# A change to a kernel

A Trainium2 kernel in Tile. Each change is traced through the code before it is run; then its result is given, and at the end why.

## The inputs

From the reference program:

~~~python
D_MODEL = 1024
BATCH = 1
SEQ = 512
DEPTH = 1
DEC_BATCH = 8
DEC_SEQ = 1
PAST_LEN = 2048
PAGE_SIZE = 128
N_HEADS = 16
HEAD_DIM = D_MODEL // N_HEADS
N_KV_HEADS = 4
GROUP = N_HEADS // N_KV_HEADS
KV_W = N_KV_HEADS * HEAD_DIM
D_CONV = D_MODEL
CONV_WIDTH = 31
D_FF = 4 * D_MODEL
CMP_STRIDE = 16
CMP_LEN = 2 * CMP_STRIDE
SLC_BLOCK = 64
SLC_RATIO = SLC_BLOCK // CMP_STRIDE
N_SEL = 16
WINDOW = 512
NSA_Q_BLOCK = 16
EPS = 1e-6
IN_SIZES = (2 * D_CONV, N_HEADS * HEAD_DIM) + (KV_W,) * 6 + (3 * N_HEADS, D_MODEL, D_MODEL)
IN_OFFSETS = tuple(int(v) for v in np.cumsum(IN_SIZES)[:-1])
D_IN = sum(IN_SIZES)
F32 = jnp.float32
kernel_name = "hybrid_conformer_nsa_decode_step"
~~~

The reference program's inputs, by name, type and shape:

~~~text
x_prompt: float32 [1, 512, 1024]
x_sample: float32 [8, 1, 1024]
cache_cmp_kv: float32 [1, 160, 128, 2, 4, 64]
cache_slc_kv: float32 [1, 160, 128, 2, 4, 64]
state_win_kv: float32 [1, 8, 512, 2, 4, 64]
state_conv: float32 [1, 8, 30, 1024]
page_table: int32 [8, 16]
ln1_g: float32 [1, 1024]
w_in: float32 [1, 1024, 6704]
cmp_pos: float32 [1, 32, 2, 64]
cmp_w: float32 [1, 32, 2]
cmp_w1: float32 [1, 2, 64, 64]
cmp_w2: float32 [1, 2, 64, 64]
conv_w: float32 [1, 31, 1024]
conv_b: float32 [1, 1024]
conv_ln_g: float32 [1, 1024]
conv_ln_b: float32 [1, 1024]
w_conv_pw: float32 [1, 1024, 1024]
w_out: float32 [1, 1024, 1024]
ln2_g: float32 [1, 1024]
w_up: float32 [1, 1024, 4096]
w_down: float32 [1, 4096, 1024]
lnf_g: float32 [1024]
~~~

## The kernel

This version passes the check below. Parts that the changes do not touch are left out, as marked.

~~~python
from contextlib import ExitStack, nullcontext
import numpy as np
import concourse.bass as bass
import concourse.tile as tile
from concourse import mybir
from concourse.bass import ds
from concourse._compat import with_exitstack
F32 = mybir.dt.float32
F32R = mybir.dt.float32r
I32 = mybir.dt.int32
AF = mybir.ActivationFunctionType
OP = mybir.AluOpType
AX = mybir.AxisListType
PSUM = bass.MemoryType.PSUM
P = 128
NP_ = 512
NB = 8
T = NP_ + NB
HT = T - 2 * P
HS = (slice(0, 2 * P), slice(2 * P, T))
D = 1024
KD = D // P
NH = 16
NKV = 4
HD = 64
CW = 31
FF = 4096
EPS = 1e-6
FILL = 3000
TL_S = True
KTS_B, SG_B, U1, Y1, UP1 = 4, 6, 2, 2, 2
SC_D = (0, 1)
PS1 = {"pss": 2, "pst": 2, "pso": 1, "psp": 1}
PS2 = {"psx": 4, "psy": 2}
PS3 = {"psd": 4, "pst": 4}
PP_B, DH_B, TQ_B, PT_B, BM_B = 4, 2, 1, 3, 1
SORDER = (8, 9, 0, 1, 2, 3, 4, 5, 6, 7)
LOW2 = lambda nc: nc.vector
CG_B, QK_B, NPB = 4, 1, 2
CONV_D = (0, 1, 2, 3, 4, 5, 6, 7)
CONV_S, W_V2 = (), 20
PT_A = (0, 1)
RT_E = lambda nc: nc.gpsimd
PRI_C, PRI_S, PRI_V, W_V = 2000, 500, 300, 40
GF_E = lambda nc: nc.gpsimd
PARTS = ((0, 4), (4, 7), (7, 8))
PRI_H, PRI_U, CV1 = 200, 0, 8
WR_B, RT_B, VT_B = 3, 5, 1
DUP_E = lambda nc: nc.scalar
PFIRST, MRG = True, True
U_AT, V_AT = 175, 191
U_EARLY = (48, 72, 0, 0)
POOL_P, PROJ_D = True, False
W_P, W_D, W_S, W_D2, W_C, W_U = 50, 70, 130, 12, 64, 12
WIN_E = lambda nc: nc.gpsimd
BIG = 1e30
FLOOR = 1e25
QS = -(HD ** -0.5)
C_U = 0
C_Q = 2048
C_KC, C_VC, C_KS, C_VS, C_KW, C_VW = (3072 + 256 * i for i in range(6))
C_NG = 4608
C_GC = 4656
C_GA = 5680
def shape_constants():
    f = np.float32
    c = {}
    c["ident"] = np.eye(P, dtype=f)
    p = np.arange(P)
    dist = p[:, None] + 384 - np.arange(512)[None, :]
    c["dbase"] = np.where(dist >= 0, dist, BIG).astype(f)
    t = (np.arange(4)[:, None] * P + p[None, :]).T
    dist = t[:, :, None] - (16 * np.arange(32) + 31)[None, None, :]
# ... lines 74 to 89 left out
    c["scb"] = np.tile(scb, (4, 1)).astype(f)
# ... lines 91 to 99 left out
    c["lt"] = np.broadcast_to((n[None, :] < n[:, None]).astype(f), (32, 30, 30)).copy()
    c["iof"] = np.concatenate([(p % 8 * 4)[:, None] + np.arange(4)[None, :], p[:, None] // 8 == np.arange(16)[None, :],
                               (p % 32 * 2)[:, None] + np.arange(2)[None, :], p[:, None] // 32 == np.arange(4)[None, :],
                               (p[:, None, None] // 64 == np.arange(2)[None, :, None]).repeat(16, 2).reshape(P, 32)
# ... lines 104 to 110 left out
def hybrid_layer(ctx: ExitStack, tc: tile.TileContext, I, C, O):
    nc = tc.nc
    (o_yp, o_ys, o_cmp_p, o_cmp_s, o_slc_p, o_slc_s, o_win_p, o_win_s, o_conv_p, o_conv_s) = O
    w_in = I["w_in"][0]
    w_pw = I["w_conv_pw"][0]
    w_out = I["w_out"][0]
    w_up = I["w_up"][0]
    w_down = I["w_down"][0]
    xp = I["x_prompt"][0]
    xs = I["x_sample"].rearrange("b s d -> (b s) d")
    state_win = I["state_win_kv"][0].rearrange("b l j h d -> b l (j h d)")
    state_conv = I["state_conv"][0]
    kv_tok = lambda a: a[0, 0].rearrange("(t p) j h d -> p t j h d", p=P)
    act, dve, pool, pe = nc.scalar, nc.vector, nc.gpsimd, nc.tensor
    def f32(ap):
        return ap.bitcast(F32)
    def area(name, bufs=1, side="left"):
        st = ExitStack()
        return st, st.enter_context(tc.tile_pool(name=name, bufs=bufs, side=side, reuse_waits="tile"))
    consts = ctx.enter_context(tc.tile_pool(name="consts", bufs=1))
# ... lines 131 to 136 left out
    PS = {}
    def phase(key, name, bufs):
        st = ctx.enter_context(ExitStack())
        pool_ = st.enter_context(tc.tile_pool(name=name, bufs=1, space=PSUM, reuse_waits="tile"))
        for tag, n in bufs.items():
            PS[tag] = pool_, n
        PS[key] = st
    def pstile(shape, name, tag):
        pool_, n = PS[tag]
        return pool_.tile(shape, F32, name=name, tag=tag, bufs=n)
    def psd(name="psd"):
        return pstile([P, HT], name, "psd")
    def pss(shape, name="pss"):
        return pstile(shape, name, "pss")
    def pst(shape, name="pst"):
        return pstile(shape, name, "pst")
    def psj(shape, name="psj"):
        return pstile(shape, name, "psd" if PROJ_D else "pst")
    def psp(shape, name="psp"):
        return pstile(shape, name, "psp")
    def pso(shape, name="pso"):
        return pstile(shape, name, "pso")
    def psx(shape, name="psx"):
        return pstile(shape, name, "psx")
    def psy(shape, name="psy"):
        return pstile(shape, name, "psy")
    phase("d", "psd", {"psd": 2})
    phase("x", "ps1", PS1)
    def const(shape, name, dt=F32):
        return consts.tile(shape, dt, name=name)
    def hold(shape, name, dt=F32):
        return keep.tile(shape, dt, name=name)
    ini, init = area("init")
    def once(shape, name, dt=F32):
        return init.tile(shape, dt, name=name)
    def bcast(ap, n):
        return bass.AP(tensor=ap.tensor, offset=ap.offset, ap=[[0, P], [1, n]])
    def newton(r, v, tmp):
        dve.tensor_mul(tmp, r, r)
        dve.tensor_mul(tmp, tmp, v)
        dve.tensor_scalar(tmp, tmp, -0.5, 1.5, op0=OP.mult, op1=OP.add)
        dve.tensor_mul(r, r, tmp)
    xts = []
    for j in range(4):
        xt = once([P, D], f"xt{j}")
        nc.sync.dma_start(xt, xp[P * j:P * j + P])
        xts.append(xt)
    xt = once([P, D], "xt4")
    nc.sync.dma_start(xt[:NB], xs)
    xts.append(xt)
    ident = const([P, P], "ident")
    nc.scalar.dma_start(ident, C["ident"])
    g1b = once([P, D], "g1b")
    nc.scalar.dma_start(g1b, bcast(I["ln1_g"], D))
    sqs = [once([P, D], f"sq{j}") for j in range(2)]
    ones = const([P, P], "ones")
    pool.memset(ones, 1.0 / D)
    pti = once([P, NB, 16], "pti", I32)
    nc.scalar.dma_start(pti.rearrange("p b a -> p (b a)"), bcast(I["page_table"], 16 * NB))
    iof = once([P, 59], "iof")
    nc.scalar.dma_start(iof, C["iof"])
    ptf = once([P, NB], "ptf")
    pta = once([P, NB, 16], "pta")
    gix = const([P, NB, 4], "gix", I32)
    ptc = once([P, NB, 4], "ptc")
    gic = ckp.tile([P, NB, 4, 2], I32, name="gic")
    gib = const([P, 4], "gib", I32)
    pm = once([P, 192], "pm")
    wq = once([P, 2, 8], "wq")
    wqb = once([P, 2], "wqb")
    wpa = ckp.tile([P, 4, 2, 32], F32, name="wpa")
    wpb = ckp.tile([P, 2, P], F32, name="wpb")
    vr = once([40, P], "vr")
    wc = const([P, 32, 2], "wc")
    wp = once([32, 2], "wp")
    pos2 = once([32, 2, 2, HD], "pos2")
    w1bd = ckp.tile([P, 2, P], F32, name="w1bd")
    w2r = once([P, 2, P], "w2r")
    pool.memset(w1bd, 0.0)
    pool.memset(w2r, 0.0)
    w2bd = ckp.tile([P, 2, P], F32, name="w2bd")
    cwr = once([CW, D], "cwr")
    slope = plp.tile([P, NH], F32, name="slope")
    dbase = plp.tile([P, 512], F32, name="dbase")
    dcmp = plp.tile([P, 4, 32], F32, name="dcmp")
    vT = const([P, 40], "vT")
    g2v, cbv, lgv, lbv, g1v = (vT[:, 8 * i:8 * i + 8] for i in range(5))
    half_ln = const([P, 16], "half_ln")
    cwT = const([P, KD, CW], "cwT")
    pev = const([P, 2], "pev")
    def small_loads():
        nc.sync.dma_start(wc, bcast(I["cmp_w"], 64).rearrange("p (w j) -> p w j", j=2))
        nc.sync.dma_start(wp, I["cmp_w"][0])
        nc.sync.dma_start(pm, C["pm"])
        cw_ = I["cmp_w"]
        for s in range(2):
            nc.sync.dma_start(wq[:, s], bass.AP(tensor=cw_.tensor, offset=cw_.offset + 32 * s, ap=[[0, 32], [8, 4], [1, 8]]))
        nc.sync.dma_start(wqb, bass.AP(tensor=cw_.tensor, offset=cw_.offset + 32, ap=[[0, 8], [2, 16], [1, 2]]))
        for r in range(2):
            nc.sync.dma_start(pos2[:, :, r], I["cmp_pos"][0])
        for s in range(2):
            nc.sync.dma_start(w1bd[64 * s:64 * s + 64, :, 64 * s:64 * s + 64], I["cmp_w1"][0].rearrange("j d e -> d j e"))
            nc.sync.dma_start(w2r[64 * s:64 * s + 64, :, 64 * s:64 * s + 64], I["cmp_w2"][0].rearrange("j e f -> e j f"))
        nc.sync.dma_start(slope, C["slope"])
        nc.sync.dma_start(dbase, C["dbase"])
        nc.sync.dma_start(dcmp, C["dcmp"])
        for i, n in enumerate(("ln2_g", "conv_b", "conv_ln_g", "conv_ln_b", "ln1_g")):
            nc.sync.dma_start(vr[8 * i:8 * i + 8], I[n][0].rearrange("(k p) -> k p", p=P))
        nc.sync.dma_start(cwr, I["conv_w"][0])
    def small_prep():
        for i in range(8):
            a = wpa[:, i // 2, i % 2]
            with after(last):
                dve.tensor_scalar(a, pm[:, :32], wq[:, 0, i:i + 1], None, op0=OP.mult)
            dve.scalar_tensor_tensor(a, pm[:, 32:64], wq[:, 1, i:i + 1], a, op0=OP.mult, op1=OP.add)
        for j in range(2):
            with after(last):
                dve.tensor_scalar(wpb[:, j], pm[:, 64:], wqb[:, j:j + 1], None, op0=OP.mult)
        pool.tensor_scalar(w2bd, w2r, 0.5, 1.0, op0=OP.mult, op1=OP.mult)
        ps = pst([P, 2])
        for j in range(2):
            pe.matmul(ps[:, j:j + 1], pos2[:, j].rearrange("p r d -> p (r d)"), wp[:, j:j + 1], start=True, stop=True)
        dve.tensor_copy(pev, ps)
        ps = pst([P, 40])
        pe.transpose(ps, vr, ident[:40, :40])
        act.copy(vT, ps)
        dve.tensor_scalar(half_ln, vT[:, 16:32], 0.5, None, op0=OP.mult)
        ps = pst([P, KD, 32])
        for k in range(KD):
            pe.transpose(ps[:, k, :CW], cwr[:, P * k:P * k + P], ident[:CW, :CW])
        dve.tensor_copy(cwT, ps[:, :, :CW])
    cache_c = I["cache_cmp_kv"][0].rearrange("a (j r) k h d -> (a j) (r k h d)", r=2)
    cache_s = I["cache_slc_kv"][0].rearrange("a (j q r) k h d -> (a j q) (r k h d)", j=8, q=4)
    cache_b = I["cache_cmp_kv"][0].rearrange("a r k h d -> (a r) (k h d)")
    def gather(cache, ix, g):
        pool.indirect_dma_start(out=g.rearrange("p r f -> p (r f)"), out_offset=None, in_=cache,
                                in_offset=bass.IndirectOffsetOnAxis(ap=ix, axis=0))
    rs = once([P, 3, 5], "rs")
    ss = once([P, 5], "ss")
    dve.memset(ss, 1.0)
    act.activation(rs[:, 2], ss, AF.Sqrt)
    def norm1():
        def squares(j):
            n = P if j < 4 else NB
            sq = sqs[int(j == 1)]
            if j == 1:
                dve.scalar_tensor_tensor(sq[:n], xts[j][:n], 1.0, xts[j][:n], op0=OP.mult, op1=OP.mult,
                                         accum_out=ss[:n, j:j + 1])
            else:
                act.activation(sq[:n], xts[j][:n], AF.Square, accum_out=ss[:n, j:j + 1])
        def stats(c):
            dve.tensor_scalar(rs[:, 1, c], ss[:, c], 1.0 / D, EPS, op0=OP.mult, op1=OP.add)
            act.activation(rs[:, 0, c], rs[:, 1, c], AF.Sqrt)
            dve.reciprocal(rs[:, 0, c], rs[:, 0, c])
            newton(rs[:, 0, c], rs[:, 1, c], rs[:, 2, c])
        def scale(j):
            n = P if j < 4 else NB
            dve.scalar_tensor_tensor(xts[j][:n], xts[j][:n], rs[:n, 0, j:j + 1], g1b[:n], op0=OP.mult, op1=OP.mult)
        def turn(j):
            n = P if j < 4 else NB
            for kk in range(2):
                ps = pst([P, 4, P])
                for k in range(4):
                    c = (4 * kk + k) * P
                    pe.transpose(ps[:, k, :n], xts[j][:n, c:c + P], ident[:n, :n])
                oh = hH[:, 4 * kk:4 * kk + 4, P * j:P * j + n]
                act.copy(oh, ps[:, :, :n])
                last = dve.tensor_sub(hL[:, 4 * kk:4 * kk + 4, P * j:P * j + n], ps[:, :, :n], f32(oh))
            return last
        squares(0)
        squares(1)
        stats(slice(0, 2))
        squares(2)
        scale(0)
        scale(1)
        squares(3)
        squares(4)
        turn(0)
        stats(slice(2, 5))
        turn(1)
        scale(2)
        scale(3)
        turn(2)
        scale(4)
        turn(3)
        last = turn(4)
        pt4 = pta.rearrange("p b (i a) -> p (b i) a", a=4)
        dve.tensor_tensor(pt4, pti.rearrange("p b (i a) -> p (b i) a", a=4), iof[:, None, 22:26].to_broadcast([P, 4 * NB, 4]),
                          op=OP.mult)
        dve.tensor_reduce(ptc.rearrange("p b i -> p (b i)"), pt4, axis=AX.X, op=OP.add)
        for rh in range(2):
            dve.tensor_scalar(gic[:, :, :, rh], ptc, 64.0, iof[:, 20 + rh:21 + rh], op0=OP.mult, op1=OP.add)
        pt2 = pta.rearrange("p (t u) a -> p t (u a)", u=2)
        dve.tensor_tensor(pt2, pti.rearrange("p (t u) a -> p t (u a)", u=2), iof[:, None, 26:58].to_broadcast([P, 4, 32]), op=OP.mult)
        dve.tensor_reduce(ptf[:, :4], pt2, axis=AX.X, op=OP.add)
        dve.tensor_scalar(gib, ptf[:, :4], 128.0, iof[:, 58:59], op0=OP.mult, op1=OP.add)
        dve.tensor_tensor(pta, pti, iof[:, None, 4:20].to_broadcast([P, NB, 16]), op=OP.mult)
        dve.tensor_reduce(ptf, pta, axis=AX.X, op=OP.add)
        for b in range(NB):
            dve.scalar_tensor_tensor(gix[:, b], ptf[:, b:b + 1].to_broadcast([P, 4]), 32.0, iof[:, :4], op0=OP.mult, op1=OP.add)
        return last
    hH = hp.tile([P, KD, T], F32R, name="hH", tag="H")
    hL = hp.tile([P, KD, T], F32R, name="hL", tag="L")
    early = {}
    LOW = [pool]
    RAW = [wts, WR_B]
    def wfetch(w, pieces, r0=0):
        raws = []
        for h in range(2):
            raw = RAW[0].tile([P, KD // 2, P], F32, name="wraw", tag="raw", bufs=RAW[1])
            o = 0
            for c, n in pieces:
                r = r0 + D // 2 * h
                nc.sync.dma_start(raw[:, :, o:o + n], w[r:r + D // 2, c:c + n].rearrange("(k p) c -> p k c", p=P))
                o += n
            raws.append(raw)
        return raws
    def wload(w, pieces, r0=0, low=None):
        raws = early.pop(pieces[0][0], None) or wfetch(w, pieces, r0)
        o = sum(n for c, n in pieces)
        wh = wts.tile([P, KD, P], F32R, name="wh")
        wl = wts.tile([P, KD, P], F32R, name="wl")
        for h, raw in enumerate(raws):
            a, b = wh[:, KD // 2 * h:KD // 2 * h + KD // 2, :o], wl[:, KD // 2 * h:KD // 2 * h + KD // 2, :o]
            act.copy(a, raw[:, :, :o])
            (low or LOW[0]).tensor_tensor(b, raw[:, :, :o], f32(a), op=OP.subtract)
        return wh, wl
    def after(ins):
        return tc.issue_after(ins.ins) if ins else nullcontext()
    def dense(wh, wl, aH, aL, evac, n=P, ins=None, halves=(0, 1)):
        for hf in halves:
            c = HS[hf]
            ps = psd()[:, :c.stop - c.start]
            for k in range(KD):
                with after(ins):
                    pe.matmul(ps[:n], wh[:, k, :n], aH[:, k, c], start=(k == 0), stop=False)
                pe.matmul(ps[:n], wh[:, k, :n], aL[:, k, c], start=False, stop=False)
                pe.matmul(ps[:n], wl[:, k, :n], aH[:, k, c], start=False, stop=(k == KD - 1))
            evac(hf, c, ps)
    def pcols(hf):
        return 2 * P * hf, 2 * P
    Qz = hold([P, 2, NB, 32], "Qz")
    pool.memset(Qz, 0.0)
    KX = hold([P, 2, 16], "KX")
    news = hold([P, 2, 256], "news")
    gtok = ckp.tile([P, 4, 48], F32, name="gtok")
# ... lines 383 to 385 left out
    ckD = plp.tile([P, NKV, 2, 32], F32R, name="ckD")
    VcD = plp.tile([32, NKV, HD], F32, name="VcD")
    compK = ckp.tile([P, 2, NB, P], F32, name="compK")
    compV = ckp.tile([P, NB, 256], F32, name="compV")
# ... lines 390 to 392 left out
    def temp(name):
        return temps.tile([P, T], F32, name=name, tag="temp")
    QC, KV, built = {}, {}, set()
    def cmp_kv(ap):
        kvc = attnT[:, 4:]
        kvs = ap.tile([P, 4, NB], F32, name="kvs")
        for f in range(4):
            wh, wl = wload(w_in, [((C_KC, C_VC)[f // 2] + P * (f % 2), P)])
            def ev(hf, c, ps):
                p0, n = pcols(hf)
                act.copy(kvc[:, f, p0:p0 + n], ps[:, :n])
                if hf == 1:
                    dve.tensor_copy(kvs[:, f], ps[:, n:])
            dense(wh, wl, hH, hL, ev)
            yield
        for t in range(5):
            n = P if t < 4 else NB
            ps = psj([P, 4, P])
            for f in range(4):
                pe.transpose(ps[:n, f, :], kvc[:, f, P * t:P * t + P] if t < 4 else kvs[:, f], ident)
            tok = temp("tok")[:, :NP_]
            act.copy(tok[:n], ps[:n].rearrange("p f c -> p (f c)"))
# ... lines 415 to 419 left out
        pa_ = ap.tile([P, 512], F32, name="pf", tag="a")
# ... lines 421 to 436 left out
        for j in range(2):
            pe.matmul(ps[:, j], w1bd[:, j], pf[:, 0, j].rearrange("p h c -> p (h c)"), start=True, stop=True)
        act.activation(hid, ps, AF.Tanh, scale=0.5)
        dve.scalar_tensor_tensor(hid, hid, 1.0, ps, op0=OP.add, op1=OP.mult)
        ps = psj([P, 2, 32])
# ... lines 442 to 453 left out
    def ngates():
        wh, wl = wload(w_in, [(C_NG, 48)])
        ngT = temp("ngT")
        def ev(hf, c, ps):
            act.activation(ngT[:48, c], ps[:48], AF.Tanh, scale=0.5)
        dense(wh, wl, hH, hL, ev, n=48)
        dve.tensor_scalar(ngT[:48], ngT[:48], 0.5, 0.5, op0=OP.mult, op1=OP.add)
        ps = psj([P, 4, 48])
        for t in range(4):
            pe.transpose(ps[:, t], ngT[:48, P * t:P * t + P], ident[:48, :48])
        act.copy(gtok, ps)
        for r in range(3):
# ... lines 466 to 471 left out
    def project(g):
# ... lines 473 to 478 left out
        for t in range(2):
            wh, wl = wload(w_in, [(C_Q + 256 * g + P * t, P)])
            def ev(hf, c, ps):
                act.activation(qc[:, t, c], ps, AF.Copy, scale=QS)
                if hf == 1:
                    for s in range(2):
                        act.copy(Qz[64 * s_:64 * s_ + 64, half, :, 4 * g + 2 * t + s], qc[64 * s:64 * s + 64, t, NP_:])
            dense(wh, wl, hH, hL, ev)
            yield
        for j in range(2):
            wh, wl = wload(w_in, [((C_KS, C_VS)[j] + 64 * g, 64), ((C_KW, C_VW)[j] + 64 * g, 64)])
            if j == 1:
                kt = temp("kt")
# ... lines 492 to 497 left out
            for t in range(4):
                pe.transpose(ps[:, t], kt[:, P * t:P * t + P], ident)
            tok = vtok if j == 1 else temp("tok")[:, :NP_].rearrange("p (t r d) -> p t r d", t=4, r=2)
            act.copy(tok.rearrange("p t r d -> p t (r d)"), ps)
            for r, o in enumerate((o_slc_p, o_win_p)):
                nc.sync.dma_start(kv_tok(o)[:, :, j, g], tok[:, :, r])
            ps = psj([NB, P])
            pe.transpose(ps, kt[:, NP_:], ident)
            for r in range(2):
                dve.tensor_copy(news[32 * j:32 * j + NB, r, 64 * g:64 * g + 64], ps[:, 64 * r:64 * r + 64])
# ... lines 508 to 510 left out
    RT, HP, HV = {}, [], []
    def build_q(g, pr, ap):
        qc = QC[g]
        t = RT[g, "q", pr] = ap.tile([P, 2, NP_], F32R, name="rt", bufs=RT_B)
        for e in range(2):
            a, o = 64 * e, 64 - 64 * e
            act.copy(t[a:a + 64, e], qc[a:a + 64, pr, :NP_])
            RT_E(nc).tensor_tensor(t[o:o + 64, e], qc[a:a + 64, pr, :NP_], f32(t[a:a + 64, e]), op=OP.subtract)
        if pr == 1:
            built.add(g)
    def build_k(g, r, ap):
        kv = KV[g]
        t = RT[g, "k", r] = ap.tile([P, 2, NP_], F32R, name="rt", bufs=RT_B)
        a, o = 64 * r, 64 - 64 * r
        act.copy(t[a:a + 64, 0], kv[a:a + 64, 0, :NP_])
        dve.tensor_sub(t[a:a + 64, 1], kv[a:a + 64, 0, :NP_], f32(t[a:a + 64, 0]))
        DUP_E(nc).dma_start(f32(t[o:o + 64]), f32(t[a:a + 64]))
    def build_v(g, ap):
        vt = RT[g, "v"] = ap.tile([P, 4, 2, HD], F32, name="vt", bufs=VT_B)
        act.copy(vt, KV[g][:, 1, :NP_].rearrange("p (t r d) -> p t r d", t=4, r=2))
    def attend(g, ap):
# ... lines 532 to 543 left out
        for pr in range(2):
            hs = (2 * pr, 2 * pr + 1)
            dhs, dcs = [], []
            for hh in hs:
                h = 4 * g + hh
                dh = ap.tile([P, 512], F32, name="dh", bufs=DH_B)
                dc = ap.tile([P, 4, 32], F32, name="dc", bufs=2)
                pool.tensor_scalar(dh, dbase, slope[:, h:h + 1], 1.0, op0=OP.mult, op1=OP.mult)
                pool.tensor_scalar(dc, dcmp, slope[:, h:h + 1], 1.0, op0=OP.mult, op1=OP.mult)
                dhs.append(dh)
                dcs.append(dc)
            po = pso([P, 512])
            rq, vt = RT[g, "q", pr], RT[g, "v"]
            for r in (0, 1, -1):
# ... lines 558 to 560 left out
                st = ap.tile([P, 3, 2, 4], F32, name="st", bufs=3)
                for e, hh in enumerate(hs):
                    if r < 0:
                        pc = ap.tile([P, 4, 32], F32, name="pc", bufs=2)
                        psc = pss([P, 4, 32])
                        phs.append([pc[:, i] for i in range(4)])
                    else:
                        pp = ap.tile([P, 1280], F32, name="pp", bufs=PP_B)
                        phs.append([pp[:, 64 * i * (i + 1):64 * (i + 1) * (i + 2)] for i in range(4)])
                    for i in range(4):
                        nk = P * (i + 1)
# ... lines 572 to 575 left out
                        for l in range(2):
                            k = ckD[:, g, l] if r < 0 else RT[g, "k", r][:, l, :nk]
                            hpe = pe.matmul(ps, q, k, start=(l == 0), stop=(l == 1))
                        HP.append(hpe)
                        bias = dcs[e][:, i] if r < 0 else dhs[e][:, 384 - P * i:512]
                        ph = phs[e][i]
                        HV.append(dve.tensor_tensor_reduce(out=ph, in0=ps, in1=bias, scale=1.0, scalar=FLOOR, op0=OP.add,
                                                           op1=OP.min, accum_out=st[:, 0, e, i:i + 1]))
                        act.activation(ph, ph, AF.Exp, scale=-1.0, bias=st[:, 0, e, i:i + 1], accum_out=st[:, 1, e, i:i + 1])
                        if r >= 0:
                            yield
# ... lines 587 to 599 left out
                c = 16 * (r + 1) + 4 * g + 2 * pr
                for es in ((slice(0, 2),) if MRG else (slice(0, 1), slice(1, 2))):
                    dve.tensor_scalar(sm[:, es], sm[:, es], 1e-30, None, op0=OP.max)
                    dve.reciprocal(rr[:, es], sm[:, es])
# ... lines 604 to 611 left out
                for js in ((0,), (1,), (2, 3)) if r >= 0 else ((0,),):
                    n = P if r >= 0 else 32
                    pts = []
                    for e in range(2):
                        ps = pst([P, 512])
                        off, o = {}, 0
                        for j in js:
                            off[j] = o
                            for i in range(j, 4):
                                pe.transpose(ps[:n, o:o + P], phs[e][i][:, P * j:P * j + n], ident)
                                o += P
                        pt = ap.tile([P, 512], F32, name="pt", bufs=PT_B)
                        (act.copy if e in PT_A else dve.tensor_copy)(pt[:n, :o], ps[:n, :o])
                        pts.append(pt)
                    for j in js:
                        v = vt[:, j, r] if r >= 0 else VcD[:, g]
# ... lines 628 to 633 left out
    def pool_cache(pp):
        ps_ = psp if POOL_P else pst
        for b in range(NB):
            po = psp([P, 2, 256])
            if b % 2 == 0:
                bd = pp.tile([P, 1, 512], F32, name="bd")
                gather(cache_b, gib[:, b // 2:b // 2 + 1], bd)
            for rh in range(2):
                gs = []
                for i in range(4):
                    g = pp.tile([P, 2, 512], F32, name="cg", bufs=CG_B)
                    gather(cache_c, gic[:, b, i, rh:rh + 1], g)
                    gs.append(g)
                for r in range(2):
                    for j in range(2):
# ... lines 649 to 651 left out
                yield
            h = slice(64 * (b % 2), 64 * (b % 2) + 64)
            for j in range(2):
                pe.matmul(po[:, j], wpb[h, j], bd[h, 0, 256 * j:256 * j + 256], start=False, stop=True, skip_group_check=True)
            acc = pp.tile([P, 512], F32, name="acc", tag="a")
            act.copy(acc, po.rearrange("p j f -> p (j f)"))
            ps = ps_([P, 4, P])
            for f in range(4):
                pe.transpose(ps[:, f], acc[:, P * f:P * f + P], ident)
            pl = pp.tile([P, 2, 256], F32, name="pl", tag="a")
            for j in range(2):
                act.activation(pl[:, j], ps[:, 2 * j:2 * j + 2].rearrange("p f c -> p (f c)"), AF.Identity, bias=pev[:, j:j + 1])
            yield
            for j in range(2):
                ps = ps_([P, 256])
                pe.matmul(ps, w1bd[:, j], pl[:, j], start=True, stop=True)
                hid = pp.tile([P, 256], F32, name="hidc", bufs=1)
                act.activation(hid, ps, AF.Tanh, scale=0.5)
                dve.scalar_tensor_tensor(hid, hid, 1.0, ps, op0=OP.add, op1=OP.mult)
                ps = ps_([P, 2, P])
# ... lines 672 to 679 left out
    def sample_cmp(bp, msk, oC):
        bt = lambda shape, name: bp.tile(shape, F32, name=name)
# ... lines 682 to 697 left out
        for u in range(2):
            dve.tensor_tensor_reduce(out=pc[:, u], in0=ps[:, u], in1=scb, scale=1.0, scalar=FLOOR, op0=OP.add, op1=OP.min,
                                     accum_out=sv[:, u, 0:1])
            act.activation(pc[:, u], pc[:, u], AF.Exp, scale=-1.0, bias=sv[:, u, 0:1], accum_out=sv[:, u, 1:2])
# ... lines 702 to 744 left out
    class Sample:
        def __init__(self, sp, gp, msk, oC):
            self.sp, self.gp, self.msk, self.oC = sp, gp, msk, oC
            t = lambda sh, n, p=sp: p.tile(sh, F32, name=n)
            self.acc = t([P, NB + 2, 256], "sacc")
            self.st = t([P, 2, NB + 2], "sst")
            self.sn = t([32, 2, NB], "snew")
            for n, sh, p in (("sb_slc", [P, 4, P], gp), ("sb_win", [P, 4, P], gp), ("sel", [P, 32], sp), ("selw", [P, 4, 32], sp)):
                setattr(self, n, p.tile(sh, F32, name=n, tag="bm", bufs=BM_B) if n == "sb_win" else t(sh, n, p))
                nc.sync.dma_start(getattr(self, n), C[n])
        def first(self):
            ps = psx([32, NB, 2])
            for b in range(NB):
                for h in range(2):
                    pe.matmul(ps[:, b], Qz[:, h, b], KX[:, h, b:b + 9:8], start=(h == 0), stop=(h == 1))
            dve.tensor_copy(self.sn.rearrange("p s b -> p b s"), ps)
            yield
        def cached(self, b, q):
            g = self.gp.tile([P, 4, 512], F32, name="sg", bufs=SG_B)
            gather(cache_s, gix[:, b, q:q + 1], g)
            return g
        def window(self, b):
            g = self.gp.tile([P, 4, 512], F32, name="sg", bufs=SG_B)
            WIN_E(nc).dma_start(g, state_win[b].rearrange("(p r) f -> p r f", r=4))
            return g
        def attend(self, col):
            sp, st = self.gp, self.st
            if col < NB:
                bias = sp.tile([P, 4, P], F32, name="bm", tag="bm", bufs=BM_B)
# ... lines 774 to 778 left out
            for e in range(4 // NPB):
# ... lines 780 to 784 left out
                for i in range(NPB * e, NPB * e + NPB):
                    b = col if col < NB else 4 * (col - NB) + i
                    kt = [sp.tile([P, 512], F32, name="kts", tag="kts", bufs=KTS_B) for h in range(2)]
                    g = self.cached(b, i) if col < NB else self.window(b)
                    gs.append(g)
                    for h in range(2):
                        ps = psx([P, 4, P])
                        for r in range(4):
                            pe.transpose(ps[:, r], g[:, r, P * h:P * h + P], ident)
                        act.copy(kt[h], ps.rearrange("p r k -> p (r k)"))
                    for h in range(2):
                        pe.matmul(pq[32 * i:32 * i + 32], Qz[:, h, b], kt[h], start=(h == 0), stop=(h == 1))
                    yield
                t = sp.tile([P, 512], F32, name="tq", tag="tq", bufs=TQ_B)[lo:hi]
                dve.tensor_tensor_reduce(out=t, in0=pq[lo:hi], in1=bias[lo:hi].rearrange("p r k -> p (r k)"), scale=1.0,
                                         scalar=FLOOR, op0=OP.add, op1=OP.min, accum_out=st[lo:hi, 0, col:col + 1])
                act.activation(t, t, AF.Exp, scale=-1.0, bias=st[lo:hi, 0, col:col + 1], accum_out=st[lo:hi, 1, col:col + 1])
                ps = psx([P, 4, w])
                for r in range(4):
                    pe.transpose(ps[:, r], t[:, P * r:P * r + P], ident[lo:hi, lo:hi])
                pt = sp.tile([P, 4, w], F32, name="spt", bufs=TQ_B)
                act.copy(pt, ps)
# ... lines 807 to 815 left out
        def finish(self):
            st, sn = self.st, self.sn
            t = lambda sh, n: self.sp.tile(sh, F32, name=n)
# ... lines 819 to 848 left out
            gt = lambda name, tag, bufs: self.gp.tile([P, 512], F32, name=name, tag=tag, bufs=bufs)
# ... lines 850 to 858 left out
            for s in range(2):
                pe.transpose(ps[:, s], xn[:, s], ident[:32, :32])
            dve.tensor_copy(wn[32:32 + NB], ps)
            for s in range(2):
                dve.tensor_tensor(rN[32:32 + NB, s], wn[32:32 + NB, s, None, :].to_broadcast([NB, NB, 32]),
                                  ident[32:32 + NB, 32:32 + NB, None].to_broadcast([NB, NB, 32]), op=OP.mult)
            yield
            po = psy([P, 2, 256])
            ni = slice(32, 32 + NB)
            for n in range(4):
                for b in range(NB):
# ... lines 870 to 876 left out
            for u in range(2):
                ps = psx([HD, NKV, 4, 32])
                for g in range(NKV):
                    pe.transpose(ps[:, g].rearrange("p i m -> p (i m)"), oc[:, u, HD * g:HD * g + HD], ident)
                for g in range(NKV):
                    for par in range(2):
# ... lines 883 to 885 left out
    U, Y = {}, {}
    cdone = []
    def utile():
        return uy1.tile([P, 552], F32, name="u", bufs=U1)
    def ytile(k):
        p, n = (uy1, Y1) if k < Y1 else (UY["p"], KD - Y1)
        return p.tile([P, T], F32, name="y", bufs=n)
    def u_proj():
        for k in range(KD):
# ... lines 895 to 900 left out
            ah = temp("ah")
            wh, wl = wload(w_in, [(C_U + P * k, P)])
            dense(wh, wl, hH, hL, lambda hf, c, ps: act.activation(ah[:, c], ps, AF.Copy, scale=0.5), ins=ins)
            wh, wl = wload(w_in, [(C_U + D + P * k, P)])
            tb = temp("tb")
            u = utile()
            pool.memset(u[:, :30], 0.0)
            def ev(hf, c, ps):
                act.activation(tb[:, c], ps, AF.Tanh, scale=0.5)
                dve.scalar_tensor_tensor(u[:, 30 + c.start:30 + c.stop], tb[:, c], 1.0, ah[:, c], op0=OP.add,
                                         op1=OP.mult)
# ... lines 912 to 916 left out
    def chan_sum():
        while "acc" in UY and pend:
            acc = UY["acc"][:, :NP_]
            if "sum" in UY:
                dve.tensor_add(acc, acc, pend.pop()[:, :NP_])
            elif len(pend) > 1:
                dve.tensor_add(acc, pend.pop()[:, :NP_], pend.pop()[:, :NP_])
                UY["sum"] = True
            else:
                return
    def conv_taps(ks, share):
        prev = None
        for k in ks:
# ... lines 930 to 936 left out
            if share:
                act.activation(yk, u[:, 0:NP_], AF.Identity, scale=cwT[:, k, 0:1], bias=cbv[:, k:k + 1])
            else:
                with after(HV[V_AT] if k == max(UP1, ks[0]) and V_AT else prev):
                    dve.tensor_scalar(yk, u[:, 0:NP_], cwT[:, k, 0:1], cbv[:, k:k + 1], op0=OP.mult, op1=OP.add)
            for w in range(1, CW):
                if share:
                    tm = temp("ctm")[:, :NP_]
                    act.activation(tm, u[:, w:w + NP_], AF.Copy, scale=cwT[:, k, w:w + 1])
                    pool.tensor_tensor(yk, yk, tm, op=OP.add)
                else:
                    prev = dve.scalar_tensor_tensor(yk, u[:, w:w + NP_], cwT[:, k, w:w + 1], yk, op0=OP.mult, op1=OP.add)
                if w % 4 == 0:
                    yield
            cdone.append(k)
            pend.append(y)
            chan_sum()
    def conv_state(pp):
        for a in range(2):
            sr = pp.tile([P, 2, 512], F32, name="sr", tag="cg", bufs=CG_B).rearrange("p a c -> p (a c)")[:120]
            last = nc.sync.dma_start(sr, state_conv[4 * a:4 * a + 4].rearrange("b w c -> (b w) c"))
            for kk in range(2):
                ps = (psp if POOL_P else pst)([P, 4, 4, 30])
                for k in range(4):
                    c = P * (4 * kk + k)
                    pe.transpose(ps[:, k].rearrange("p b w -> p (b w)"), sr[:, c:c + P], ident[:120, :120])
                tm = pp.tile([P, 512], F32, name="tm", tag="a")[:, :480].rearrange("p (k b w) -> p k b w", k=4, b=4)
                w = cwT[:, 4 * kk:4 * kk + 4, None, 0:30].to_broadcast([P, 4, 4, 30])
# ... lines 965 to 970 left out
    def conv_sample():
# ... lines 972 to 976 left out
        for kk in range(2):
            ps = psx([38, 4, P])
            for k in range(4):
                pe.transpose(ps[:, k], uT30[:, 4 * kk + k], ident)
            ct = temp("ct")[:38, :512]
            act.copy(ct, ps.rearrange("p k c -> p (k c)"))
# ... lines 983 to 985 left out
    def colmean(src, eps, out, psum_tile, acc):
        prev = src(0)
        for k in range(1, KD):
            dve.tensor_add(acc, prev, src(k))
            prev = acc
        for hf in range(2):
            ps = psum_tile([P, HT])[:, :HS[hf].stop - HS[hf].start]
            pe.matmul(ps, ones, acc[:, HS[hf]], start=True, stop=True)
            dve.tensor_scalar(out[:, HS[hf]], ps, eps, None, op0=OP.add)
    def square(src, t):
        act.activation(t, src, AF.Square)
        return t
    def conv_norm():
# ... lines 999 to 1008 left out
        for k in range(KD):
            z = Y[k][:, :T]
            dve.tensor_sub(z, z, mean)
            sq = square(z, temp("ysq"))
            if prev is not None:
                dve.tensor_add(acc, prev, sq)
                sq = acc
            prev = sq
            if k % 2:
                yield
# ... lines 1019 to 1025 left out
        dve.tensor_scalar(v5[:NB, 0, 4:], ps[:NB, 4:5], EPS, None, op0=OP.add)
        act.activation(v5[:, 1], v5[:, 0], AF.Sqrt)
        dve.reciprocal(v5[:, 1], v5[:, 1])
        newton(v5[:, 1], v5[:, 0], v5[:, 2])
        dg = acc[:, :512].rearrange("p (j t) -> p j t", j=4)
        for j in range(4):
            dve.tensor_scalar(dg[:, j], ident, v5[:, 1, j:j + 1], float(D), op0=OP.mult, op1=OP.mult)
        dve.tensor_scalar(acc[:, 512:], ident[:, :NB], v5[:, 1, 4:5], float(D), op0=OP.mult, op1=OP.mult)
        for hf in range(2):
            ps = psd()[:, :HS[hf].stop - HS[hf].start]
# ... lines 1036 to 1039 left out
    def conv_act(cH, cL):
        for k in range(KD):
            z = Y[k][:, :T]
            dve.tensor_mul(z, z, UY["rstd"])
            th, v = temp("th"), temp("v")
            act.activation(th, z, AF.Tanh, scale=half_ln[:, k:k + 1], bias=half_ln[:, 8 + k:9 + k])
            act.activation(v, z, AF.Identity, scale=half_ln[:, k:k + 1], bias=half_ln[:, 8 + k:9 + k])
            dve.scalar_tensor_tensor(v, th, 1.0, v, op0=OP.add, op1=OP.mult)
            act.copy(cH[:, k], v)
            dve.tensor_sub(cL[:, k], v, f32(cH[:, k]))
            yield
    def gate_attn():
        for k in range(KD):
            wh, wl = wload(w_in, [(C_GA + P * k, P)])
            ga = temp("ga")
            def ev(hf, c, ps):
                act.activation(ga[:, c], ps, AF.Tanh, scale=0.5)
                p0, n = pcols(hf)
                a = attnT[:, k, p0:p0 + n]
                dve.scalar_tensor_tensor(a, ga[:, p0:p0 + n], 1.0, a, op0=OP.add, op1=OP.mult)
            dense(wh, wl, hH, hL, ev)
            dve.tensor_scalar(sA[:, k], ga[:, NP_:], 1.0, None, op0=OP.add)
            yield
    def gate_conv():
        for k in range(KD):
            wh, wl = wload(w_in, [(C_GC + P * k, P)])
            gc = GC[k] = gcp.tile([P, T], F32, name="gc", bufs=KD)
            dense(wh, wl, hH, hL, lambda hf, c, ps: act.activation(gc[:, c], ps, AF.Tanh, scale=0.5))
            yield
    def merge(cH, cL, mH, mL):
        for k in range(KD):
            gc = GC[k]
            wh, wl = wload(w_pw, [(P * k, P)])
            def ev(hf, c, ps):
                g = gc[:, c]
                dve.scalar_tensor_tensor(g, g, 1.0, ps, op0=OP.add, op1=OP.mult)
                dve.tensor_add(g, attnT[:, k, c], g)
                act.activation(mH[:, k, c], g, AF.Copy, scale=0.5)
                dve.scalar_tensor_tensor(mL[:, k, c], g, 0.5, f32(mH[:, k, c]), op0=OP.mult, op1=OP.subtract)
            dense(wh, wl, cH, cL, ev)
            yield
    def run(*gens, until=None):
        gens = [e if len(e) == 3 else [e[0], e[1], 0.0] for e in gens]
        while gens and (until is None or any(e[0] is until for e in gens)):
            e = min(gens, key=lambda e: (e[2] + 0.5) / e[1])
            try:
                next(e[0])
                e[2] += 1
            except StopIteration:
                gens.remove(e)
        return [(e[0], e[1]) for e in gens]
    def seq(*gens):
        for g in gens:
            yield from g
    def urgent(g, n):
        while True:
            h = tc.high_priority(offset=n) if n else nullcontext()
            with h:
                try:
                    next(g)
                except StopIteration:
                    return
            yield
    def alternate(a, n, b, m):
        live = [(a, n), (b, m)]
        while live:
            for e in list(live):
                for _ in range(e[1]):
                    try:
                        next(e[0])
                    except StopIteration:
                        live.remove(e)
                        break
                    yield
    class low_priority:
        def __enter__(self):
            self.g = tc.high_priority(offset=-FILL)
            self.g.__enter__()
        def __exit__(self, *a):
            self.g.__exit__(*a)
    def filler(g):
        while True:
            with low_priority():
                try:
                    next(g)
                except StopIteration:
                    return
            yield
    for c in (C_Q, C_Q + P) if PFIRST else (C_KC, C_KC + P):
        early[c] = wfetch(w_in, [(c, P)])
    with tc.manual_schedule():
        last = norm1()
    small_loads()
    small_prep()
    ini.close()
    def after_start(g):
        while True:
            with tc.issue_after(last.ins):
                try:
                    next(g)
                except StopIteration:
                    return
            yield
    qk_s, qkp = area("qkp")
    def qk(name):
        return qkp.tile([P, 4, T], F32, name=name, tag="qk", bufs=QK_B)
    pa, ap = area("ap")
    uy1_s, uy1 = area("uy1", side="right")
    msk, oC = uy1.tile([P, NB, 32], F32, name="msk"), uy1.tile([P, 2, 256], F32, name="oC")
    pl2_s, plp2 = area("plp2", side="right")
    UY = {}
    def project_all():
        if PFIRST:
            yield from project(0)
            yield from ngates()
        yield from cmp_kv(plp2)
        if not PFIRST:
            yield from ngates()
            yield from project(0)
        for g in range(1, NKV):
            yield from project(g)
# ... lines 1161 to 1174 left out
    def lowered(g, n):
        while True:
            with tc.high_priority(offset=-n):
                try:
                    next(g)
                except StopIteration:
                    return
            yield
# ... lines 1183 to 1199 left out
    S = Sample(sp, sgp, msk, oC)
    sA = sp.tile([P, KD, NB], F32, name="sA")
    GC, cs2 = {}, []
    def sample_stage():
        yield from urgent(S.first(), PRI_C)
        for col in SORDER:
            yield from urgent(S.attend(col), PRI_S)
    def conv_post():
        UY["acc"] = UY["p"].tile([P, T], F32, name="cacc")
        UY["v5"] = UY["p"].tile([P, 3, 5], F32, name="v5")
# ... lines 1210 to 1218 left out
        cs2.extend(hp.tile([P, KD, T], F32R, name=n, tag=n[1]) for n in ("cH", "cL"))
        yield from conv_act(*cs2)
    def gates():
        yield from gate_attn()
        yield from gate_conv()
# ... lines 1224 to 1231 left out
    x1 = x1p.tile([P, KD, T], F32, name="x1")
# ... lines 1233 to 1238 left out
    mH = m2.tile([P, KD, T], F32R, name="mH")
    mL = m2.tile([P, KD, T], F32R, name="mL")
    gs, gp = area("gp", side="right")
    def residual():
        for j in range(5):
            n = P if j < 4 else NB
            xt = gp.tile([P, D], F32, name="xr", tag="p4", bufs=2)
            nc.sync.dma_start(xt[:n], xp[P * j:P * j + P] if j < 4 else xs)
            for kk in range(2):
                ps = pst([P, 4, P])
                for k in range(4):
                    c = (4 * kk + k) * P
                    pe.transpose(ps[:, k, :n], xt[:n, c:c + P], ident[:n, :n])
                act.copy(x1[:, 4 * kk:4 * kk + 4, P * j:P * j + n], ps[:, :, :n])
            yield
# ... lines 1254 to 1258 left out
    xgH = hp.tile([P, KD, T], F32R, name="xgH", tag="H")
    xgL = hp.tile([P, KD, T], F32R, name="xgL", tag="L")
    for k in range(KD):
        wh, wl = wload(w_out, [(P * k, P)])
        def ev(hf, c, ps):
            dve.tensor_add(x1[:, k, c], x1[:, k, c], ps)
        dense(wh, wl, mH, mL, ev)
        act.activation(xgH[:, k], x1[:, k], AF.Copy, scale=g2v[:, k:k + 1])
        dve.scalar_tensor_tensor(xgL[:, k], x1[:, k], g2v[:, k:k + 1], f32(xgH[:, k]), op0=OP.mult, op1=OP.subtract)
    ms, xacc = temp("ms"), temp("xacc")
# ... lines 1269 to 1272 left out
    y8 = ep.tile([NB, D], F32, name="y8")
    gfb = ep.tile([P, D], F32, name="gfb")
    nc.sync.dma_start(gfb, bass.AP(tensor=I["lnf_g"].tensor, offset=I["lnf_g"].offset, ap=[[0, P], [1, D]]))
    fv = ep.tile([P, 3, 5], F32, name="fv")
    dve.memset(fv, 1.0)
    act.activation(fv[:, 2], fv[:, 1], AF.Sqrt)
    fe = ep.tile([P, 2, 5], F32, name="fe")
    dve.memset(fe, 1.0)
# ... lines 1281 to 1291 left out
    def up(hc):
        a = aT[hc] = apool.tile([P, 2, 4, T], F32R, name="aT", bufs=3)
        for k in range(4):
            wh, wl = wload(w_up, [(512 * hc + P * k, P)], low=dve)
            def ev(hf, c, ps):
                rl = temp("rl")[:, c]
                act.activation(rl, ps, AF.Relu)
                act.activation(a[:, 0, k, c], rl, AF.Square)
                dve.tensor_mul(rl, rl, rl)
                dve.tensor_sub(a[:, 1, k, c], rl, f32(a[:, 0, k, c]))
            dense(wh, wl, xgH, xgL, ev)
# ... lines 1303 to 1305 left out
            def __init__(self, l):
                self.l = l
            def __getitem__(self, ix):
                p, k, c = ix
                return (a0, a1)[k // 4][p, self.l, k % 4, c]
        for hs, k in [((0, 1), k) for k in range(KD)] if q < 3 else [((hf,), k) for hf in range(2) for k in range(KD)]:
            wh, wl = wload(w_down, [(P * k, P)], r0=D * q, low=dve)
            def ev(hf, c, ps):
                dve.tensor_add(x1[:, k, c], x1[:, k, c], ps)
# ... lines 1315 to 1320 left out
    def tokens(hf, k):
        js = range(2 * hf, 2 * hf + 2)
        ps = pst([P, 2, P])
        for j in js:
            pe.transpose(ps[:, j - 2 * hf], x1[:, k, P * j:P * j + P], ident)
        act.copy(yt[:, 2 * hf:2 * hf + 2, P * k:P * k + P], ps)
        p = next(i for i, (a, b) in enumerate(PARTS) if a <= k < b)
        a, b = PARTS[p]
        if hf == 1:
            if k == a:
                held[p] = pst([NB, 4, P])
            pe.transpose(held[p][:, k - a], x1[:, k, NP_:], ident)
        if k < b - 1:
            return
        c = slice(P * a, P * b)
        if hf == 1:
            act.copy(y8[:, c], held[p][:, :b - a].rearrange("p k c -> p (k c)"))
        for j in range(2 * hf, 2 * hf + 2 + hf):
            y, n = (yt[:, j, c], P) if j < 4 else (y8[:, c], NB)
            if j % 2:
                dve.scalar_tensor_tensor(temp("sqd")[:n, :P * (b - a)], y, 1.0, y, op0=OP.mult, op1=OP.mult,
                                         accum_out=fv[:n, p, j:j + 1])
            else:
                act.activation(temp("sqa")[:n, :P * (b - a)], y, AF.Square, accum_out=fv[:n, p, j:j + 1])
            if p < 2:
                GF_E(nc).tensor_tensor(y, y, gfb[:n, c], op=OP.mult)
    def final(hf):
        js = slice(2 * hf, 2 * hf + 2 + hf)
        f0, f1, f2 = (fv[:, i, js] for i in range(3))
        c = slice(P * PARTS[2][0], D)
        dve.tensor_add(f0, f0, f1)
        dve.tensor_add(f0, f0, f2)
        dve.scalar_tensor_tensor(f1, f0, 1.0 / D, fe[:, 1, js], op0=OP.mult, op1=OP.add)
        act.activation(f0, f1, AF.Sqrt)
        dve.reciprocal(f0, f0)
        newton(f0, f1, f2)
        for j in range(js.start, js.stop):
            y, n = (yt[:, j], P) if j < 4 else (y8, NB)
            r = fv[:n, 0, j:j + 1]
            if j % 2:
                act.activation(y[:, :c.start], y[:, :c.start], AF.Copy, scale=r)
            else:
                dve.tensor_scalar(y[:, :c.start], y[:, :c.start], r, None, op0=OP.mult)
# ... lines 1364 to 1376 left out
_INS = ["x_prompt", "x_sample", "cache_cmp_kv", "cache_slc_kv", "state_win_kv", "state_conv", "page_table", "ln1_g", "w_in",
        "cmp_pos", "cmp_w", "cmp_w1", "cmp_w2", "conv_w", "conv_b", "conv_ln_g", "conv_ln_b", "w_conv_pw", "w_out",
        "ln2_g", "w_up", "w_down", "lnf_g"]
_OUTS = [(1, 512, 1024), (8, 1, 1024), (1, 1, 512, 2, 4, 64), (1, 8, 1, 2, 4, 64), (1, 1, 512, 2, 4, 64),
         (1, 8, 1, 2, 4, 64), (1, 1, 512, 2, 4, 64), (1, 8, 512, 2, 4, 64), (1, 1, 30, 1024), (1, 8, 30, 1024)]
def kernel(**inputs):
# ... lines 1383 to 1385 left out
    arrays, I, C, O = {}, {}, {}, []
    for name in _INS:
        a = np.ascontiguousarray(inputs[name])
        arrays[f"in_{name}_dram"] = a
        I[name] = nc.dram_tensor(f"in_{name}_dram", a.shape, mybir.dt.from_np(a.dtype), kind="ExternalInput").ap()
    for name, a in shape_constants().items():
        arrays[f"c_{name}_dram"] = a
        C[name] = nc.dram_tensor(f"c_{name}_dram", a.shape, F32, kind="ExternalInput").ap()
    for i, shape in enumerate(_OUTS):
        O.append(nc.dram_tensor(f"out_{i}_dram", shape, F32, kind="ExternalOutput").ap())
# ... lines 1396 to 1400 left out
~~~

## The check

Each version is built for the chip and then run in the instruction-level simulator with its race detector on. The run must end, and the outputs must be finite and agree with the reference within bounds. A version can fail by a data race, a semaphore race, a deadlock, NaN or inf, wrong values, a read of memory that it has not written, or a refusal by the build. The simulator fills memory that was never written with NaN and refuses most reads of bytes that still belong to an earlier tile. Tile gives a tile its slot at its first write; tiles of one tag take their slots in the order in which the code first writes them, while other ready work may be reordered; a deadlock over slots is found when the kernel is built.

## Change 1, to the kernel above

~~~diff
--- before.py
+++ after.py
@@ -43,7 +43,7 @@
 RT_E = lambda nc: nc.gpsimd
 PRI_C, PRI_S, PRI_V, W_V = 2000, 500, 300, 40
 GF_E = lambda nc: nc.gpsimd
-PARTS = ((0, 4), (4, 7), (7, 8))
+PARTS = ((0, 4), (4, 6), (6, 8))
 PRI_H, PRI_U, CV1 = 200, 0, 8
 WR_B, RT_B, VT_B = 3, 5, 1
 DUP_E = lambda nc: nc.scalar
@@ -176,25 +176,24 @@
         dve.tensor_mul(tmp, tmp, v)
         dve.tensor_scalar(tmp, tmp, -0.5, 1.5, op0=OP.mult, op1=OP.add)
         dve.tensor_mul(r, r, tmp)
-    xts = []
-    for j in range(4):
-        xt = once([P, D], f"xt{j}")
-        nc.sync.dma_start(xt, xp[P * j:P * j + P])
-        xts.append(xt)
-    xt = once([P, D], "xt4")
-    nc.sync.dma_start(xt[:NB], xs)
-    xts.append(xt)
+    rs = once([P, 3, 5], "rs")
+    ss = once([P, 5], "ss")
+    dve.memset(ss, 1.0)
+    act.activation(rs[:, 2], ss, AF.Sqrt)
+    xts = [once([P, D], f"xt{j}") for j in range(5)]
+    g1b = once([P, D], "g1b")
     ident = const([P, P], "ident")
-    nc.scalar.dma_start(ident, C["ident"])
-    g1b = once([P, D], "g1b")
-    nc.scalar.dma_start(g1b, bcast(I["ln1_g"], D))
+    def xload(j):
+        nc.sync.dma_start(xts[j] if j < 4 else xts[j][:NB], xp[P * j:P * j + P] if j < 4 else xs)
+    xload(0)
+    nc.sync.dma_start(g1b, bcast(I["ln1_g"], D))
+    xload(1)
+    nc.sync.dma_start(ident, C["ident"])
     sqs = [once([P, D], f"sq{j}") for j in range(2)]
     ones = const([P, P], "ones")
     pool.memset(ones, 1.0 / D)
     pti = once([P, NB, 16], "pti", I32)
-    nc.scalar.dma_start(pti.rearrange("p b a -> p (b a)"), bcast(I["page_table"], 16 * NB))
     iof = once([P, 59], "iof")
-    nc.scalar.dma_start(iof, C["iof"])
     ptf = once([P, NB], "ptf")
     pta = once([P, NB, 16], "pta")
     gix = const([P, NB, 4], "gix", I32)
@@ -225,6 +224,8 @@
     cwT = const([P, KD, CW], "cwT")
     pev = const([P, 2], "pev")
     def small_loads():
+        nc.sync.dma_start(pti.rearrange("p b a -> p (b a)"), bcast(I["page_table"], 16 * NB))
+        nc.sync.dma_start(iof, C["iof"])
         nc.sync.dma_start(wc, bcast(I["cmp_w"], 64).rearrange("p (w j) -> p w j", j=2))
         nc.sync.dma_start(wp, I["cmp_w"][0])
         nc.sync.dma_start(pm, C["pm"])
@@ -271,19 +272,10 @@
     def gather(cache, ix, g):
         pool.indirect_dma_start(out=g.rearrange("p r f -> p (r f)"), out_offset=None, in_=cache,
                                 in_offset=bass.IndirectOffsetOnAxis(ap=ix, axis=0))
-    rs = once([P, 3, 5], "rs")
-    ss = once([P, 5], "ss")
-    dve.memset(ss, 1.0)
-    act.activation(rs[:, 2], ss, AF.Sqrt)
     def norm1():
         def squares(j):
             n = P if j < 4 else NB
-            sq = sqs[int(j == 1)]
-            if j == 1:
-                dve.scalar_tensor_tensor(sq[:n], xts[j][:n], 1.0, xts[j][:n], op0=OP.mult, op1=OP.mult,
-                                         accum_out=ss[:n, j:j + 1])
-            else:
-                act.activation(sq[:n], xts[j][:n], AF.Square, accum_out=ss[:n, j:j + 1])
+            act.activation(sqs[j % 2][:n], xts[j][:n], AF.Square, accum_out=ss[:n, j:j + 1])
         def stats(c):
             dve.tensor_scalar(rs[:, 1, c], ss[:, c], 1.0 / D, EPS, op0=OP.mult, op1=OP.add)
             act.activation(rs[:, 0, c], rs[:, 1, c], AF.Sqrt)
@@ -304,16 +296,17 @@
                 last = dve.tensor_sub(hL[:, 4 * kk:4 * kk + 4, P * j:P * j + n], ps[:, :, :n], f32(oh))
             return last
         squares(0)
+        stats(slice(0, 1))
         squares(1)
-        stats(slice(0, 2))
+        scale(0)
+        stats(slice(1, 2))
+        scale(1)
+        turn(0)
         squares(2)
-        scale(0)
-        scale(1)
+        turn(1)
         squares(3)
         squares(4)
-        turn(0)
         stats(slice(2, 5))
-        turn(1)
         scale(2)
         scale(3)
         turn(2)
@@ -1125,8 +1118,10 @@
                 except StopIteration:
                     return
             yield
-    for c in (C_Q, C_Q + P) if PFIRST else (C_KC, C_KC + P):
-        early[c] = wfetch(w_in, [(c, P)])
+    early[C_Q] = wfetch(w_in, [(C_Q, P)])
+    for j in range(2, 5):
+        xload(j)
+    early[C_Q + P] = wfetch(w_in, [(C_Q + P, P)])
     with tc.manual_schedule():
         last = norm1()
     small_loads()
~~~

### Trace

1. Hunks, in order.
 - `PARTS` becomes `((0, 4), (4, 6), (6, 8))`. It touches `tokens`, `final`, the PSUM tag "pst" (`held[p]`), the columns of `yt`, `y8`, `gfb`, and the `p` index of `fv`.
 - Head of the loads: `rs`, `ss`, the memset and the Sqrt move up. `xts` becomes a list of five tiles of `init`, and `xload(j)` issues their DMAs. `g1b` and `ident` go from the scalar queue to sync. The DMAs into `pti` and `iof` are removed here.
 - `small_loads`: gains the two DMAs into `pti` and `iof`, at its top.
 - Old place of `rs`/`ss`: removed. `squares` now always uses ScalarE, into `sqs[j % 2]`.
 - Order in `norm1`: `stats` for columns 0 and 1 is split, and `scale`/`turn` come earlier.
 - Before `norm1`: `early[C_Q]`, then `xload(2..4)`, then `early[C_Q + P]`. Tag "raw" with `WR_B` = 3.

2. `PARTS`, by hand. For `hf` = 1 and k = 0, p = 0, a = 0: `held[0] = pst([NB, 4, P])`, with one transpose into `held[0][:, 0]`. At k = 3, b - 1 = 3, so four groups go to `y8[:, 0:512]`. At k = 4, p = 1 opens `held[1]`, and at k = 5 two groups go to columns 512:768. At k = 6, p = 2 opens `held[2]`, and at k = 7 two groups go to 768:1024. All eight k are covered once, and the index into `held` is at most 3.

3. Does a longer part 2 run out of "pst" slots? PS3 gives 4. Between k = 6 and k = 7 the live tiles are `held[2]` and the short-lived `ps` of each call, which `act.copy(yt[...], ps)` ends. Part 0 keeps `held[0]` over four calls, longer than part 2 does over two. The [8, 4, 128] fp32 tile is 2 KiB per partition, one bank. This count closes.

4. Do `fv` and the temporaries fit? `temp("sqd")[:n, :P * (b - a)]` is 256 wide for parts 1 and 2 against T = 520. `fv` columns p = 0, 1, 2 each get an accumulator, and `final` sums `f0`, `f1`, `f2`. `c = slice(P * PARTS[2][0], D)` is 768:1024; `y[:, :c.start]` is columns 0:768, exactly the columns multiplied by `gfb` under `if p < 2`. The treatment of columns 768:1024 in `final` is in lines left out (1364 to 1376), so it is not judged.

5. `rs` and `ss` moved up. `once` is defined at `def once`, above the new lines. `dve.memset(ss, 1.0)` precedes the Sqrt that reads `ss`, so `rs[:, 2]` is 1.0 as the Newton temporary. The temporary is overwritten by the first `tensor_mul(tmp, r, r)` in any case. Nothing is read early.

6. `squares` on ScalarE only. j = 0 writes `sqs[0]`, j = 1 `sqs[1]`, j = 2 `sqs[0]`, j = 4 `sqs[0][:8]`. Nothing reads `sqs` back; the wanted result is `ss[:n, j:j + 1]`. An ACTIVATE with an accumulator output over SBUF operands is what the Trainium skill's ScalarE page describes. For j = 4 partitions 8 to 127 of `ss` keep the memset 1.0, so `stats(slice(2, 5))` sees finite values.

7. The new order in `norm1`. `stats(slice(0, 1))` follows `squares(0)`; `scale(0)` follows `stats(slice(0, 1))`, reading `rs[:n, 0, 0:1]` and `g1b`. `scale(1)` follows `stats(slice(1, 2))`. `turn(0)` follows `scale(0)`; `turn(1)` follows `scale(1)`. `scale(2)` to `scale(4)` come after `stats(slice(2, 5))`. Each `xts[j]` is squared before `scale(j)` overwrites it. The numbers are those of the earlier order.

8. Who writes `xts`, `g1b`, `ident` before the first read? `xload(0)`, the `g1b` DMA, `xload(1)` and the `ident` DMA are issued where the tiles are made. `xload(2)`, `xload(3)`, `xload(4)` are issued in `for j in range(2, 5)`, before `last = norm1()`. `xload(4)` writes `xts[4][:NB]`, and `n = NB` bounds each read of it. `ones` still gets its memset. These close.

9. Can the raw fetches block the x loads? `wfetch` makes two "raw" tiles per call, so two calls make four against `WR_B` = 3. The fourth tile must wait until `wload` in `project` has consumed the first. `early[C_Q]` takes slots 1 and 2, then `xload(2..4)`, then `early[C_Q + P]` takes slot 3 and waits for one. The x loads precede the waiting DMA on the sync queue, so `norm1`, which `project(0)` depends on through `hH`, is not held by it. The loads of `small_loads` come after it in code order; whether `project(0)` needs any of them first hangs on lines left out, though its printed `wload` lines read only `raw`. No cycle is shown here.

10. The moved loads of `pti` and `iof`. Their only writers are now the first two lines of `small_loads`: `nc.sync.dma_start(pti.rearrange("p b a -> p (b a)"), ...)` and `nc.sync.dma_start(iof, C["iof"])`. The question is whether a reader comes earlier. The call order in the last hunk is

 `with tc.manual_schedule():`
 `    last = norm1()`
 `small_loads()`

 The tail of `norm1`, after `last = turn(4)`, holds `dve.tensor_tensor(pt4, pti.rearrange(...), iof[:, None, 22:26].to_broadcast(...), op=OP.mult)`. Then `gic` is made with `iof[:, 20 + rh:21 + rh]`, `gib` with `iof[:, 58:59]`, `ptf` from `pti` and `iof[:, None, 4:20]`, and `gix` with `iof[:, :4]`.

11. Does a hunk move that tail? The `norm1` hunk ends at `turn(2)` with an offset of -7 lines (304 + 16 = 320 against 296 + 17 = 313). The next hunk starts at 1125 against 1118, again -7. No line in between is added or removed, so the tail stays in `norm1`. Is there another writer under these names? Step 1 lists the removal of both scalar-queue DMAs, and neither tile is memset.

12. Consequence. Tile builds its dependences from the accesses in the order in which the code makes them. A read of `pti` traced before any write of `pti` has no producer to wait for; the later DMA is ordered behind the read as a write-after-read. Thus on every schedule VectorE reads `pti` [128, 8, 16] and `iof` [128, 59] before a byte of them has landed. Tile gives a slot at the first write, so at that read the tiles do not even own bytes. Had the read run, the indices `gic`, `gib` and `gix` would come from NaN fill or another tile's leftovers, and the gathers of the caches would use them.

13. How does it surface first? The read is met in `norm1`, before any gather, so wrong indices, NaN in an output and wrong values lie downstream. A tile with no slot at its read might also be refused or left unplaced by the builder; the printed lines do not tell which. The fault itself is a read before the write.

14. Weighing. The `PARTS`, `squares`, `xload` and raw-slot changes close on the printed lines, part 2 of `final` aside. The two loads moved behind `norm1` leave `pti` and `iof` unwritten at their first reads, certain on every schedule. The forecast is a failure by a read of memory that was never written.

Verdict before the run: it reads memory that it has not written, or goes out of bounds (chance of passing: 3 in 100).

### Result

The version read memory that it had not written, or went out of bounds.

~~~text
RuntimeError: Attempt to read data for sbuf tensor pti_104 (id: 18) accessed memory that's uninitialized
~~~

## Trying a fix

Steps 10 to 12 found this fault. The message names `pti_104`, the tile that `norm1` multiplies into `pt4`, while its load sits in `small_loads`. `iof` has the same slip. Both loads must precede `norm1` and the waiting `early[C_Q + P]` fetch on the sync queue.

~~~diff
--- before.py
+++ after.py
@@ -225,6 +225,4 @@
     pev = const([P, 2], "pev")
     def small_loads():
-        nc.sync.dma_start(pti.rearrange("p b a -> p (b a)"), bcast(I["page_table"], 16 * NB))
-        nc.sync.dma_start(iof, C["iof"])
         nc.sync.dma_start(wc, bcast(I["cmp_w"], 64).rearrange("p (w j) -> p w j", j=2))
         nc.sync.dma_start(wp, I["cmp_w"][0])
@@ -1122,4 +1120,6 @@
     for j in range(2, 5):
         xload(j)
+    nc.sync.dma_start(pti.rearrange("p b a -> p (b a)"), bcast(I["page_table"], 16 * NB))
+    nc.sync.dma_start(iof, C["iof"])
     early[C_Q + P] = wfetch(w_in, [(C_Q + P, P)])
     with tc.manual_schedule():
~~~

Both loads now come before every read in the tail of `norm1`, so Tile has writers for those reads to wait on. They stand ahead of the fourth "raw" tile, which must wait with `WR_B` = 3, so that wait cannot hold them. No tile or byte is added. The remaining risk is a second fault that the first hid, chiefly the longer third part of `PARTS` in the lines left out of `final`. A pass is likely. Chance of passing: 88 in 100.

The patched version passed the check.

The run confirms that both loads, issued ahead of `norm1`, cure the fault; the patched version was not run on a chip. `small_loads` gives up those two lines. The try's "must precede" is too strong for `norm1` and for the `early[C_Q + P]` fetch: the reads need only writes that the code makes before the tail of `norm1`, and no printed line shows a cycle with the loads behind that fetch. `PARTS` passed only together with the rest.

## Why change 1 failed

Dependences follow the order in which the code makes the accesses, as Tile tracks them, so a later DMA can only be ordered behind an earlier read. Before the change the two scalar-queue loads beside the tile declarations put the writes first. A chip would be harmed too (not run): SBUF holds leftovers, and `gic`, `gib` and `gix` made from them index the gathers, which can give wrong cache rows or invalid addresses.

The trace in hindsight. Step 10 decided it, with step 11 showing by the -7 offsets on both sides that the tail stays in `norm1`; recounted, 320 against 313 and 1125 against 1118 both give -7. Step 12's "the tiles do not even own bytes" does not mean that the read has no address: the message reports a read of an sbuf tensor whose memory was uninitialized, so the program was built and the read had an address. That settles step 13's doubt over a builder refusal. Step 9 left open what `project(0)` needs, because of left-out lines; the patched version keeps the order of the raw fetches and the x loads, and passed. Step 4 left the last columns in `final` open; the pass with the same `PARTS` closes that for this check. No second fault showed.

To carry over. When a write to a tile is moved, into a helper or elsewhere, find every read of the tile, index arithmetic at a function's tail included, and check that the code still makes the write before the first read that needs it.
